# A change to a kernel

A Trainium2 kernel in raw Bass. Each change is traced through the code before it is run; then its result is given, and at the end why.

## The inputs

From the reference program:

~~~python
D_MODEL = 1024
BATCH = 1
SEQ = 256
DEPTH = 1
ATT_HEADS = 8
HEAD_DIM = 64
ATT_WIDTH = ATT_HEADS * HEAD_DIM
CONV_GROUPS = 8
CONV_WIDTH = D_MODEL - ATT_WIDTH
CONV_K = 3
FFN_CONV_K = 3
D_FF = 2816
Q_BLOCK = 128
RMS_EPS = 1e-6
IN_COLS = 3 * ATT_WIDTH + 3 * CONV_WIDTH + 2 * D_MODEL
IN_SPLITS = (ATT_WIDTH, 2 * ATT_WIDTH, 3 * ATT_WIDTH,
             3 * ATT_WIDTH + CONV_WIDTH, 3 * ATT_WIDTH + 2 * CONV_WIDTH,
             3 * ATT_WIDTH + 3 * CONV_WIDTH, 3 * ATT_WIDTH + 3 * CONV_WIDTH + D_MODEL)
GDN_HEADS = 8
GDN_DK = 128
GDN_DV = 128
GDN_CONV = 4
GDN_CHUNK = 64
FOX_HEADS = 8
FOX_DH = 128
FOX_BLOCK = 128
D_FF_2 = 4 * D_MODEL
EPS = 1e-6
GDN_QK_W = GDN_HEADS * GDN_DK
GDN_V_W = GDN_HEADS * GDN_DV
FOX_W = FOX_HEADS * FOX_DH
IN_SPLITS_2 = (GDN_QK_W, GDN_QK_W, GDN_V_W, GDN_V_W, GDN_HEADS, GDN_HEADS,
             FOX_W, FOX_W, FOX_W, FOX_HEADS, D_MODEL, D_MODEL)
N_IN = sum(IN_SPLITS_2)
_drawn_inputs = setup_inputs
def setup_inputs(seed=0):
    out = dict(first_inputs(seed))
    for name, value in second_inputs(seed + 1).items():
        if name != "x":
            out[name + "_2"] = value
    return out
def setup_inputs(seed=0):
    import zlib
    import numpy as np
    out = dict(_drawn_inputs(seed))
    spreads = {}
    factors = {'norm_mix_g_2': 7.848,
     'gdn_norm_g_2': 8.0,
     'fox_q_norm_g_2': 21.394,
     'fox_k_norm_g_2': 8.0,
     'norm_mlp_g_2': 16.811}
    for name, (base, spread) in spreads.items():
        noise = np.random.default_rng([zlib.crc32(name.encode()), seed]).standard_normal(out[name].shape)
        drawn = base * np.exp(spread * noise) if base else spread * noise
        out[name] = __import__('jax').numpy.asarray(drawn.astype(out[name].dtype))
    for name, factor in factors.items():
        out[name] = (out[name] * factor).astype(out[name].dtype)
    return out
~~~

## The kernel

This version passes the check below. Parts that the changes do not touch are left out, as marked.

~~~python
from contextlib import ExitStack
import concourse.bass as bass
from concourse import mybir
F32 = mybir.dt.float32
F32R = mybir.dt.float32r
ALU = mybir.AluOpType
ACT = mybir.ActivationFunctionType
AX = mybir.AxisListType.X
P = 128
T = 256
D = 1024
DC = D // P
NH = 8
# ... lines 14 to 33 left out
        self.sem, self.names = sem, names
    def __call__(self, name, n=0):
        return self.sem, n * len(self.names) + self.names.index(name) + 1
class Side:
    def __init__(self):
        self.now = []
    def add(self, work):
        self.now.append(work)
    def tick(self):
        for work in list(self.now):
            if next(work, self) is self:
                self.now.remove(work)
def decays_at(r):
    return 4 + 7 * r + 9 * (r == 3)
class Ticks:
    def __init__(self):
        self.now = 0
    def to(self, n):
        assert n >= self.now
        for _ in range(n - self.now):
# ... lines 54 to 69 stand in the diff
def two_blocks(nc, x, norm_mix_pre, w_in, conv_mix_w, w_att_branch, w_conv_branch, w_out, norm_mix_post,
               norm_ffn_pre, w_up, conv_ffn_w, w_down, norm_ffn_post, norm_mix_g_2, w_in_2, gdn_conv_w_2,
               gdn_a_log_2, gdn_dt_bias_2, gdn_norm_g_2, fox_q_norm_g_2, fox_k_norm_g_2, fox_f_bias_2,
               w_proj_gdn_2, w_proj_fox_2, w_out_2, norm_mlp_g_2, w_up_2, w_down_2, out):
    ctx = ExitStack()
    with ctx:
        base = 16640
        off = {"p": 0}
        def at(name, shape, o, dt=F32):
            return nc.alloc_sbuf_tensor_at(name, list(shape), dt, offset=base + int(o))
        def fixed(name, shape, dt=F32):
            n = 4
            for s in shape[1:]:
                n *= s
            t = at(name, shape, off["p"], dt)
            off["p"] += (n + 31) // 32 * 32
            return t
        def sem(name):
            return ctx.enter_context(nc.semaphore(name))
        def steps(name, *names):
            return Steps(sem(name), *names)
# ... lines 91 to 103 left out
        FG = fixed("fg", [P, 2, D])
        GP = fixed("gp", [P, D])
        ident = fixed("ident", [P, P])
# ... lines 107 to 158 left out
        gkq = reg("gkq", [P, 8, 2, T], 0)
# ... lines 160 to 168 left out
        CX = reg("CX", [NH, 2, T], 56.25)
        GR = reg("GR", [P, NH, T], 60, place=MOVES)
        CS = reg("CS", [P, NH, T], 68, place=MOVES)
        sums = nc.dram_tensor("sums", [2, NH, T], F32)
# ... lines 173 to 176 left out
        E0 = FG[:].rearrange("p a (h t) -> p (a h) t", t=T)
        E1 = GP[:].rearrange("p (h t) -> p h t", h=8)
        (G_g, G_beta, G_G, G_G2, G_cross, G_os, G_lf, G_sq, G_sk, G_D, G_Dd, G_rt) = (gv_[:, i, :, :] for i in range(12))
        G_gl, G_fac = G_os, G_lf
        last1 = reg("last1", [P, 8, 2, P], 24)
# ... lines 182 to 197 left out
        sgb = [reg(f"sgb{i}", [P, 2, T], 76 + 2 * i, place=MOVES) for i in range(2)]
        f2H = reg("f2H", [P, FC2, T], 0, F32R, place=STAYS)
        f2L = reg("f2L", [P, FC2, T], 32, F32R, place=STAYS)
        rr = [reg(f"rr{i}", [P, 2, T], 64 + 2 * i, place=STAYS) for i in range(3)]
        PS = [ctx.enter_context(nc.psum_tensor(f"ps{i}", [P, 512], F32)) for i in range(8)]
        def turn_of(n):
            return int(n > 0)
        def x2_part(t, a, h):
            return t[:, 4 * h:4 * h + 4, a * P:(a + 1) * P]
        def x2_ps(a, h):
            return PS[3 + 2 * a + h][:].rearrange("p (c t) -> p c t", c=4)
        def flat(ap):
            return ap.rearrange("p c t -> p (c t)")
        def mid(ap, n):
            return ap.unsqueeze(1).broadcast_to([ap.shape[0], n, ap.shape[1]])
        def last(ap, n):
            return ap.unsqueeze(2).broadcast_to([ap.shape[0], ap.shape[1], n])
        def e_of(r):
            hs = slice(4 * (r % 2), 4 * (r % 2) + 4)
            return E1[:, hs, :] if r >= 2 else E0[:, hs, 0:P]
        def sq_of(r):
            return Tm[:, r % 4 // 2, 4 * (r % 2):4 * (r % 2) + 4, :]
        def half_of(k, a, j):
            return gv[:, j, a] if k == 2 else gkq[:, j, k, a]
        def heads4(ap):
            return ap.rearrange("p (h t) -> p h t", h=4)
        ld_x = [sem(f"ld_x{a}") for a in range(2)]
        ld_r, ld_rows, ld_hb, ld_gp, ld_gn, ld_gsw, stored = (
            sem(n) for n in ("ld_r", "ld_rows", "ld_hb", "ld_gp", "ld_gn", "ld_gsw", "stored"))
        N_ROWS = 14
        raw = [sem(f"raw_in{i}") for i in range(NRAW)]
        raw_rest = sem("raw_in_rest")
        hi = steps("w_hi", "half")
        lo = steps("w_lo", "half")
        lop = steps("w_lo_pool", "half")
        mm = steps("mm_end", "part")
        cst = steps("constants", "id0", "id", "np", "on", "tri0", "tri", "mka0", "mka1", "mka", "uf0", "uf", "ui0", "ui1", "ui", *(f"uv{k}" for k in range(6)),
                    "ul0", "ul", "ob0", "ob", "mk0", "mk1", "mk", "ml0",
                    *(f"ml{i}{k}" for i in range(2) for k in "abc"), "mlh", "m0", "m1", "m2", "pp")
        nsq = steps("norm_sq", "sq")
        nrs = steps("norm_rstd", "var", "pow")
        nsc = steps("norm_scaled", "lo", "up")
        ntr = steps("norm_turned", "turn")
# ... lines 241 to 255 left out
        cva = steps("conv_act", "cc", "y0", "y1", "hi")
# ... lines 257 to 266 left out
        fca = steps("up_conv_act", "y0", "y1")
# ... lines 268 to 274 left out
        spe = steps("small_pe", "proj", "turn", "cum", "gs")
        sdv = steps("small_dve", "gst", "gsl", "gsm", "x1", "mx1", "sp1", "na", "g", "mx2", "sp2", "x2", "mx3", "sp3", "lf", "c1", "c2",
# ... lines 277 to 283 left out
        fnsq = steps("fqk_sq", "sq")
        fnr = steps("fqk_sum", "red")
        fnd = steps("fqk_scaled", "s")
        fnp = [steps("fq_rstd", "a", "b", "c"), steps("fk_rstd", "a", "b")]
        fnt = steps("fqk_turned", "t")
        fnk = steps("fqk_done", "fin")
        fvv = steps("fv_kept", "v")
        fox_pe = [steps(f"fox_pe{i}", "s", "t", "o") for i in range(2)]
        fox_act = [steps(f"fox_act{i}", "x0", "x1", "n0", "n1", "sT", "oh") for i in range(2)]
        fox_dve = [steps(f"fox_dve{i}", "b0", "b1", "mask", "r0", "r1", "rec", "ol") for i in range(2)]
        sums_out, sums_in, gates_in = (sem(n) for n in ("sums_out", "sums_in", "gates_in"))
        gca = steps("gdn_conv_act", "y0", "y1")
        gcd = steps("gdn_conv_dve", "y10", "y20", "y30", "y11", "y21", "y31")
        gsl = steps("gdn_silu", "k", "q", "v")
        gnt = steps("gdn_turned", "t")
        gns = steps("gdn_squared", "s")
        gnr = steps("gdn_summed", "r")
        gnd = steps("gdn_scale", "e", "i", "D")
        gnp = steps("gdn_root", "rt")
        gkk = steps("gdn_products", "p")
        gat = steps("gdn_decayed", "x", "y")
        blocks_out, blocks_in, inverses_out, inverses_in = (
            sem(n) for n in ("blocks_out", "blocks_in", "inverses_out", "inverses_in"))
        b16p = steps("blocks_start", "z", "i")
        b16 = steps("blocks_inverse", "m", "s")
        levels = range(len(LEVELS))
        ch_pe = [steps(f"chain_pe{i}", "tv", *(f"{k}{i}" for i in levels for k in ("t", "p", "y"))) for i in range(4)]
        ch_act = [steps(f"chain_act{i}", *(f"T{i}" for i in levels)) for i in range(4)]
        ch_dve = [steps(f"chain_dve{i}", "rv", *(f"{k}{i}" for i in levels for k in ("U", "Y"))) for i in range(4)]
        ch_start = [steps(f"chain_start{i}", "Y") for i in range(4)]
        so_pe = [steps(f"solve_pe{i}", "W0", "Z", "o0", "W1", "o1") for i in range(2)]
        so_act = [steps(f"solve_act{i}", "W0", "o0", "W1", "o1") for i in range(2)]
        so_dve = [steps(f"solve_dve{i}", "R1") for i in range(2)]
        onA = steps("o_sq", "sq")
        onD = steps("o_dve", "red", "s2", "os", "sc")
        onP = steps("o_pow", "fa")
        otp = steps("o_turned", "t")
        otd = steps("o_gated", "g", "lo")
        oth = steps("o_hi", "hi")
        gb = steps("gate_fox", "g")
        yb = steps("y_fox", "y")
# ... lines 325 to 502 left out
        def gpsimd(e):
# ... lines 504 to 519 left out
            def constants():
                memset(ident[:], 0.0)
                select(ident[:], ALU.not_equal, 1.0, 0, [[-1, P]], 1)
# ... lines 523 to 604 left out
            def decays():
                at = Ticks()
                for r in range(4):
                    yield from at.to(decays_at(r) + 5)
# ... lines 609 to 611 left out
                    signals(e.tensor_tensor(v, v, mid(UF[:], 4), ALU.mult), epl)
            def fox_norm(n):
                k, i, a = n // 4, n % 4, n % 2
                hs = slice(4 * (i // 2), 4 * (i // 2) + 4)
                sums, root = ((G_sq, G_sk)[k][:, a, hs], (G_D, G_Dd)[k][:, a, hs])
# ... lines 617 to 619 left out
                signals(e.tensor_scalar(sums, sums, 1.0 / 128, 1e-6, ALU.mult, ALU.add), fnp[k])
                in_turn()
                signals(e.tensor_tensor(root, sums, npow[:, 0:4], ALU.pow), fnp[k])
                if k == 0:
                    in_turn()
                    signals(e.tensor_scalar(root, root, 128 ** -0.5, None, ALU.mult), fnp[k])
            def gdn():
                at = Ticks()
                yield from at.to(8)
                for s in range(2):
                    e.wait_ge(*fox_dve[s]("ol", 3))
                in_turn()
                signals(e.memset(Y16[:], 0.0), b16p)
                in_turn()
                signals(e.memset(Y16[:].rearrange("p i j -> p (i j)")[:, 0::17], 1.0), b16p)
                yield from at.to(squares_at(3) + 4)
                e.wait_ge(*gnd("e"))
# ... lines 637 to 645 stand in the diff
                e.wait_ge(*onD("os", a))
                in_turn()
                signals(e.tensor_tensor(G_fac[:, a, :], G_os[:, a, :], npow[:, 0:8], ALU.pow), onP)
            constants()
            for a in range(2):
                rstd(nrs, a, ss[:, a:a + 1], nsq("sq", a))
            low(0)
            side.add(late_constants())
            for u in range(AHEAD1[0]):
                unit(u)
            low(BEHIND1[0])
            for a in range(2):
                post_rstd(0, a)
                e.wait_ge(*px("x", a))
                rstd(nrs, a, ss[:, a:a + 1], nsq("sq", 2 + a))
            for i in range(2, FC1):
                unit(U_UP + i)
# ... lines 663 to 698 left out
        def vector(e):
# ... lines 700 to 799 left out
            def conv_mix(i):
# ... lines 801 to 804 left out
                for j in range(2):
                    e.wait_ge(*cva(f"y{j}", i))
                    mac(cvy[:, j, 1:T], pp[:, j, 0:T - 1], wc(j, 1), cvy[:, j, 1:T]).then_inc(cvd.sem)
                    e.wait_ge(*cvd(f"y1{j}", i))
# ... lines 809 to 821 left out
            def up_conv(v, every=2):
                i = v // 2
                ps, dst, cbase = main_ps(U_UP + v), (ya, yg)[v % 2][i % 2], (CG["cfa"], CG["cfg"])[v % 2]
                for j in range(2):
                    for d in (1, 2):
                        c = cbase + FC1 * (2 - d) + 2 * i + j
                        e.wait_ge(*(fca("y1", v) if d == 1 else fcd(f"y1{j}", v)))
# ... lines 829 to 839 left out
            def small():
# ... lines 841 to 845 left out
                e.wait_ge(*spe("turn"))
# ... lines 847 to 854 left out
                e.tensor_tensor(G_g, gsm[:, :, 0:8], mid(hb[:, 0, :], 2), ALU.add).then_inc(sdv.sem)
# ... lines 856 to 862 left out
                e.tensor_tensor(G_g, G_G, mid(hb[:, 1, :], 2), ALU.mult).then_inc(sdv.sem)
# ... lines 864 to 867 left out
                e.tensor_tensor(gsm[:, :, 16:24], gsm[:, :, 16:24], mid(hb[:, 2, :], 2), ALU.add).then_inc(sdv.sem)
# ... lines 869 to 876 left out
                copy(CX[:, 1, :], PS[4][0:NH, 256:512]).then_inc(sdv.sem)
                e.tensor_scalar(CX[:, 0, :], PS[4][0:NH, 0:256], -1.0, None, ALU.mult).then_inc(sdv.sem)
# ... lines 879 to 881 left out
            def decays():
                at = Ticks()
                for r in range(4):
                    yield from at.to(decays_at(r))
# ... lines 886 to 894 left out
            def fox_norm(n):
                k, i, a = n // 4, n % 4, n % 2
                hs = slice(4 * (i // 2), 4 * (i // 2) + 4)
                sums, root = ((G_sq, G_sk)[k][:, a, hs], (G_D, G_Dd)[k][:, a, hs])
# ... lines 899 to 907 left out
            def fox_attention(s):
# ... lines 909 to 914 left out
                for i in range(4):
# ... lines 916 to 920 left out
                    for n, (u, v) in enumerate(halves):
                        e.scalar_tensor_tensor(sc[:, u:v], S[:, u:v], G_D[:, n, h:h + 1], CS[:, h, 0:v - u], ALU.mult, ALU.add
# ... lines 923 to 929 left out
                    e.wait_ge(*fox_act[s]("x1", i))
# ... lines 931 to 935 left out
            def gdn_conv(v):
                ps = main_ps(U_GK + v)
                c0 = CG["gdn"] + 8 * (1, 0, 2)[v // 4] + 2 * (v % 4)
                for j in range(2):
                    for d in (1, 2, 3):
                        c = c0 + j + 24 * (3 - d)
                        dst = half_of(v // 4, slice(d, T), 2 * (v % 4) + j)
                        e.wait_ge(*(gca("y1", v) if d == 1 else gcd(f"y{d - 1}{j}", v)))
                        mac(dst, ps[:, j * 256:j * 256 + T - d], COLS[:, c:c + 1], dst).then_inc(gcd.sem)
                    yield from pause(2)
            def gdn():
                at = Ticks()
                def summed(r):
                    a, hsl = r % 4 // 2, slice(4 * (r % 2), 4 * (r % 2) + 4)
                    e.wait_ge(*gns("s", r))
                    e.tensor_reduce(G_sk[:, a, hsl], sq_of(r), AX, ALU.add).then_inc(gnr.sem)
                for r in range(4):
                    yield from at.to(squares_at(r) + 2)
                    summed(r)
                e.wait_ge(*gnr("r", 3))
                e.tensor_scalar(G_sk, G_sk, 1e-6, None, ALU.add).then_inc(gnd.sem)
                e.wait_ge(*gnd("e"))
                e.reciprocal(G_D, G_sk).then_inc(gnd.sem)
                e.wait_ge(*gnd("i"))
                e.tensor_tensor(G_D, G_D, G_beta, ALU.mult).then_inc(gnd.sem)
                e.wait_ge(*gnd("D"))
                e.wait_ge(*ecr("c", 1))
                e.wait_ge(*epl("E", 3))
# ... lines 964 to 972 stand in the diff
                e.wait_ge(*b16p("i"))
                for m in range(15):
                    n, k = m + 1, 15 - m
                    t = T16[:, 0:n * k].rearrange("p (i j) -> p i j", i=n)
                    v = Y16[:, 0:n, n:16]
                    if m:
                        e.wait_ge(*b16("s", m - 1))
                    e.tensor_tensor(t, Y16[:, 0:n, m:n].broadcast_to([P, n, k]), U16[:, m:n, n:16].broadcast_to([P, n, k]), ALU.mult
                                    ).then_inc(b16.sem)
                    e.wait_ge(*b16("m", m))
                    e.tensor_tensor(v, v, t, ALU.subtract).then_inc(b16.sem)
                    if m % 2:
                        yield from at.to(INVERT + (m + 1) // 2)
                for c in range(4):
                    a, g = c // 2, c % 2
                    yield from at.to(START_Y + c)
                    e.wait_ge(inverses_in, 16)
                    e.wait_ge(*cst("m2"))
                    e.tensor_tensor(Yt[:, a, 4 * g:4 * g + 4, :].rearrange("p h (n j) -> p h n j", j=16),
                                    Yc[:, 8 * a + 4 * g:8 * a + 4 * g + 4, :].unsqueeze(2).broadcast_to([P, 4, 8, 16]),
                                    mid(M16[:], 4).rearrange("p h (n j) -> p h n j", j=16), ALU.mult).then_inc(ch_start[c].sem)
            def turned_v(c):
                a, g = c // 2, c % 2
                at = Ticks()
                yield from at.to(turn_v_at(c) + 2)
# ... lines 998 to 1001 left out
            def chain(c):
                a, g = c // 2, c % 2
                Y, Z = (v[:, a, 4 * g:4 * g + 4, :] for v in (Yt, Tm))
                B4 = heads4(PS[3 + c][:])
                own = PS[3 + c][:, 0:256].rearrange("p (h j) -> p h j", h=4)
                pe, me = ch_pe[c], ch_dve[c]
                at = Ticks()
                for i in levels:
                    yield from at.to(level_at(c, i) + 4)
                    e.wait_ge(*pe(f"p{i}"))
                    if i < LAST:
                        e.tensor_tensor(Z[:, :, LO_], own, mid(ML[:, i, 0:64], 4), ALU.mult).then_inc(me.sem)
                    else:
                        e.tensor_scalar(Z[UP_, :, LO_], B4[UP_, :, LO_], -1.0, None, ALU.mult).then_inc(me.sem)
                    yield from at.to(level_at(c, i) + 7)
                    e.wait_ge(*pe(f"y{i}"))
                    if i < LAST:
                        e.tensor_tensor(Y[LO_, :, LO_], Y[LO_, :, LO_], own[LO_], ALU.add)
                        e.tensor_tensor(Y[UP_, :, UP_], Y[UP_, :, UP_], own[UP_], ALU.add).then_inc(me.sem)
                    else:
# ... lines 1022 to 1035 stand in the diff
                os_, s2 = G_os[:, a, :], G_sq[:, a, :]
                e.wait_ge(*onA("sq", a))
                e.tensor_reduce(os_, Tm[:, a], AX, ALU.add).then_inc(onD.sem)
                e.tensor_scalar(s2, s2, 1e-6, 128e-6, ALU.add, ALU.mult).then_inc(onD.sem)
                e.wait_ge(*onD("s2", a))
                e.scalar_tensor_tensor(os_, os_, 1.0 / 128, s2, ALU.mult, ALU.add).then_inc(onD.sem)
                yield from pause(4)
                e.wait_ge(*onP("fa", a))
                e.tensor_tensor(oSv[:, a, :, :], oSv[:, a, :, :], last(G_fac[:, a, :], P), ALU.mult).then_inc(onD.sem)
            def o_turn():
                tmps = Tm[:, 0].rearrange("p h d -> p (h d)")
                for i in range(4):
                    tmp = tmps[:, (i % 2) * 512:(i % 2) * 512 + 512]
                    sl = slice(2 * i, 2 * i + 2)
                    e.wait_ge(*otp("t", i))
                    e.wait_ge(*gzs("g", i))
                    if i >= 2:
                        e.wait_ge(*oth("hi", i - 2))
# ... lines 1054 to 1264 left out
        def scalar(e):
# ... lines 1266 to 1311 left out
            def x_high(n, gcol, g):
                e.wait_ge(*ntr("turn", 4 * turn_of(n) + g))
# ... lines 1314 to 1365 left out
            def small():
                yield from pause(5)
                tmp, tmp2, tmp3 = (stt2[:, k:k + 2, :] for k in (0, 2, 4))
                e.wait_ge(*sdv("x1"))
# ... lines 1370 to 1397 left out
            def decays():
                e.wait_ge(*sdv("GG"))
                at = Ticks()
                for r in range(4):
                    yield from at.to(decays_at(r) + 3)
                    v = e_of(r)
                    e.wait_ge(*edv("d", r))
                    if r >= 2:
                        for j in range(4):
                            h = 4 * (r % 2) + j
                            for n in range(2):
                                k = e.activation(E0[:, h, P + 64 * n:P + 64 * n + 64],
# ... lines 1410 to 1459 left out
                e.activation(dst, dst, ACT.Silu).then_inc(gsl.sem)
            def gdn():
                at = Ticks()
                for r in range(8):
                    yield from at.to(squares_at(r) + 1)
                    e.wait_ge(*gnt("t", r))
                    if r >= 4:
                        e.wait_ge(*gnr("r", r - 4))
                    else:
                        for s in range(2):
                            e.wait_ge(*fox_dve[s]("ol", 3))
                    if r < 4:
                        e.activation(sq_of(r), heads4(PS[3 + r % 5][:]), ACT.Square).then_inc(gns.sem)
                    else:
                        for j in range(4):
                            h = 4 * (r % 2) + j
                            k = e.activation(sq_of(r)[:, j, :], PS[3 + r % 5][:, j * P:(j + 1) * P], ACT.Square,
                                             accum_out=G_sq[:, r % 4 // 2, h:h + 1])
                        k.then_inc(gns.sem)
                yield from at.to(BLOCKS_OUT)
                e.wait_ge(*gat("y", NH - 1))
                for a, src in enumerate((gkq[:, :, 0, 0:P], last1[:, :, 0, :])):
                    e.dma_start(blocks[8 * a:8 * a + 8, 0:P, :].rearrange("h s t -> s h t"), src).then_inc(blocks_out, 16)
                yield from at.to(BLOCKS_IN)
                e.wait_ge(blocks_out, 32)
                for s in range(2):
                    e.wait_ge(*fox_dve[s]("ol", 3))
                e.dma_start(U16[:], blocks[:].rearrange("a s t -> (a s t)").rearrange("(p x) -> p x", p=P)[:, 0:16 * P].rearrange(
                    "p (i t) -> p i t", t=P)[:, :, 0:16]).then_inc(blocks_in, 16)
                yield from at.to(INVERSES_OUT)
                e.wait_ge(*b16("s", 14))
                e.dma_start(inverses[:], Y16[:].rearrange("p i j -> p (i j)")).then_inc(inverses_out, 16)
                yield from at.to(INVERSES_IN)
                e.wait_ge(inverses_out, 16)
                e.dma_start(Yc[:], inverses[:].rearrange("p x -> (p x)").rearrange("(a s j) -> s a j", s=P, j=16)
                            ).then_inc(inverses_in, 16)
            def chain(c):
                a, g = c // 2, c % 2
                Z = Tm[:, a, 4 * g:4 * g + 4, :]
                at = Ticks()
                for i in levels:
                    yield from at.to(level_at(c, i) + 1)
                    e.wait_ge(*ch_pe[c](f"t{i}"))
                    q = slice(0, P) if i < LAST else LO_
                    copy(Z[q, :, q], heads4(PS[3 + c][:])[q, :, q]).then_inc(ch_act[c].sem)
            def solve(g):
                hsl = slice(4 * g, 4 * g + 4)
# ... lines 1507 to 1513 stand in the diff
                        copy(gv[:, hsl, a * P:(a + 1) * P], heads4(PS[3 + 2 * a + g][:])).then_inc(me.sem)
                    else:
                        copy(oSv[:, a, hsl, :], heads4(PS[3 + g][:])).then_inc(me.sem)
                        if g:
                            side.add(o_norm(a))
            def o_norm(a):
                yield from pause((3, 1)[a])
                for g in range(2):
                    e.wait_ge(*so_act[g](f"o{a}"))
                e.activation(Tm[:, a], oSv[:, a, :, :], ACT.Square).then_inc(onA.sem)
            def o_turn():
                tmps = Tm[:, 0].rearrange("p h d -> p (h d)")
                for i in range(4):
                    yield from pause(2)
                    e.wait_ge(*otd("g", i))
                    copy(flat(oaH[:, 2 * i:2 * i + 2, :]), tmps[:, (i % 2) * 512:(i % 2) * 512 + 512]).then_inc(oth.sem)
                    yield
# ... lines 1531 to 1695 left out
            def gdn_begins():
                silu(gkq[:, :, 0, :], 3)
                silu(gkq[:, :, 1, :], 7)
# ... lines 1699 to 1757 left out
        def tensor(e):
            side = Side()
            def turn(o, i):
                return e.transpose(o, i, ident[:])
            def mul(o, l, r, start=True, stop=True):
                return e.matmul(o, l, r, start=start, stop=stop, skip_group_check=True)
            def unit(u, xh, xl, x_hi=None, x_lo=None, fresh=False, by_parts=False, from_norm=False, at=None, begins=None):
                _, kc, mode, bank, k0, first, done = units[u]
# ... lines 1766 to 1784 left out
                for n, (c, q, j) in enumerate(order):
                    o = main_ps(u, c) if mode == "A" else main_ps(u)[:, c * 256:(c + 1) * 256]
                    use = bank + c if mode == "A" else bank
# ... lines 1788 to 1812 left out
            def part(u, a, xh, xl, x_hi, x_lo, at=None, begins=None):
                _, kc, _, bank, k0, first, done = units[u]
# ... lines 1815 to 1818 left out
                for n, (q, j) in enumerate(order):
                    if first and n == 0:
                        e.wait_ge(*frees[bank + a - MAIN])
# ... lines 1822 to 1855 left out
                    if (q, j) == (7, 1):
                        k.then_inc(mm.sem)
                    if n % 6 == 5:
                        side.tick()
                        if n // 6 + 1 == at:
                            begins()
            def first_up_turn(a):
                e.wait_ge(*upk("k", a))
                for j in range(2):
                    if a == 0:
                        e.wait_ge(*frees[units[U_UP + j][3] - MAIN])
                    for c in range(2):
                        k = turn(main_ps(U_UP + j)[:, c * 256 + a * P:c * 256 + (a + 1) * P],
                                 XS[:, a, j * 256 + c * P:j * 256 + (c + 1) * P])
                if a:
                    k.then_inc(upt.sem)
            def warm(n):
# ... lines 1873 to 1879 stand in the diff
                        b, j = 3 + c // 2, c % 2
                        if c in (0, 4):
                            e.wait_ge(*nsc(("lo", "up")[c // 4], 2 * n + a))
                        k = turn(PS[b][:, j * 256 + a * P:j * 256 + (a + 1) * P], XS[:, a, c * P:(c + 1) * P])
                        if a and j:
                            k.then_inc(ntr.sem)
            def x2_turn(n, a, h):
                e.wait_ge(*nsc(("lo", "up")[h], 2 * n + a))
                for c in range(4):
                    k = turn(x2_ps(a, h)[:, c, :], XS[:, a, (4 * h + c) * P:(4 * h + c + 1) * P])
                k.then_inc(x2t.sem)
            def x2_hi(n, a, q):
                return x2h("hi", 4 * (n - 1) + 2 * a + q // 4)
            def x2_lo(n, a, q):
                return x2l("lo", 4 * (n - 1) + 2 * a + q // 4)
            def x2_of():
                return (lambda a, q: x2_hi(2, a, q)), (lambda a, q: x2_lo(2, a, q))
            def turns_of_out2(i, a):
                e.wait_ge(*w2s("s", 2 * i + a))
                for c in range(4 * i, 4 * i + 4):
                    k = turn(PS[3 + c // 2][:, (c % 2) * 256 + a * P:(c % 2) * 256 + (a + 1) * P], XS[:, a, c * P:(c + 1) * P])
# ... lines 1901 to 1910 left out
            def rest_of_gains():
# ... lines 1912 to 1914 left out
                for src, n, c in ((R1, 47, 0), (R2, 66, 47), (R3, 66, 113), (R4, 96, 179)):
                    k = e.transpose(PS[7][:, c:c + n], src[0:n, :], ident[0:n, 0:n])
                k.then_inc(gn.sem)
                settle(6)
            def attention():
# ... lines 1920 to 1932 left out
                for i in range(4):
# ... lines 1934 to 1937 left out
                    for s in range(2):
                        C = PS[4 + 2 * s]
                        for n, sp_ in enumerate((spH, spL)):
                            mul(C[:, 0:384], TRI[:], sp_[:, s, :], n == 0, False)
                            k = mul(C[:, 128:256], ones[:], sp_[:, s, 256:384], False, n == 1)
# ... lines 1943 to 1950 left out
                    for s in range(2):
                        O, h = PS[7][64 * s:64 * s + 64, :], s + 2 * i
                        mul(O[:, 0:256], vS[:, 0, h * 64:(h + 1) * 64], d[:, s, 0:256], True, False)
                        k = mul(O[:, 128:256], vS[:, 1, h * 64:(h + 1) * 64], d[:, s, 256:384], False, True)
# ... lines 1955 to 1957 left out
            def small():
# ... lines 1959 to 1969 left out
                for a in range(2):
                    k = e.transpose(ps[:, 256 + 48 * a:304 + 48 * a], gst[:, a * P:(a + 1) * P], ident[0:48, 0:48])
# ... lines 1972 to 1975 left out
                mul(ps4[0:NH, 0:128], G_lf[:, 0, :], UF[:], True, True)
                mul(ps4[0:NH, 128:256], G_lf[:, 0, :], ones[:].bitcast(F32), True, False)
                mul(ps4[0:NH, 128:256], G_lf[:, 1, :], UF[:], False, True)
                for a in range(2):
                    k = mul(ps4[0:NH, 256 + a * P:256 + (a + 1) * P], G_g[:, a, :], UI[:])
# ... lines 1981 to 1985 left out
                mul(ps5[:, 0:16], UI[:], gg)
                mul(ps5[:, 16:32], UV[:], gg)
                mul(ps5[:, 32:40], UL[:], G_g[:, 0, :])
                mul(ps5[:, 40:48], UL[:], G_g[:, 0, :], True, False)
                mul(ps5[:, 40:48], ONE0[:], G_g[:, 1, :], False, True).then_inc(spe.sem)
            def fox_norm(n):
# ... lines 1992 to 1996 left out
                for j in range(4):
                    h = 4 * (i // 2) + j
                    t = turn(PS[6 + n % 2][:, j * P:(j + 1) * P], (fqm, fkm)[k][:, a, h * P:(h + 1) * P])
                t.then_inc(fnt.sem)
            def fox_attention(s):
# ... lines 2002 to 2004 left out
                for i in range(4):
# ... lines 2006 to 2011 left out
                    mul(S[:, 0:128], fqT[:, h, 0:128], fkT[:, h, 0, :])
                    mul(S[:, 128:384].rearrange("p (a d) -> p a d", a=2), fqT[:, h, 128:256], fkT[:, h]).then_inc(me.sem)
                    if s:
                        settle(7)
                    yield from pause(15)
                    e.wait_ge(*ac("n1", i))
                    for n in range(3):
                        k = turn(S[:, n * P:(n + 1) * P], sc[:, n * P:(n + 1) * P])
# ... lines 2020 to 2022 left out
                    e.wait_ge(*fvv("v", 2 * (h // 4) + 1))
                    if i:
                        e.wait_ge(*dv("ol", i - 1))
                    mul(O[:, 0:256], fvm[:, 0, h * P:(h + 1) * P], sT[s][:, 0:256], True, False)
                    mul(O[:, 128:256], fvm[:, 1, h * P:(h + 1) * P], sT[s][:, 256:384], False, True).then_inc(me.sem)
                    yield from pause(3)
            def gdn():
                at = Ticks()
                for r in range(8):
                    yield from at.to(squares_at(r))
                    a, g = r % 4 // 2, r % 2
                    e.wait_ge(*gsl(("k", "q")[r // 4]))
                    if r >= 5:
                        e.wait_ge(*gns("s", r - 5))
                    else:
                        for s in range(2):
                            e.wait_ge(*fox_dve[s]("ol", 3))
                    for j in range(4):
                        k = turn(PS[3 + r % 5][:, j * P:(j + 1) * P], gkq[:, 4 * g + j, r // 4, a * P:(a + 1) * P])
# ... lines 2042 to 2059 stand in the diff
                yield from at.to(turn_v_at(c))
                e.wait_ge(*gsl("v"))
                e.wait_ge(*gat("y", NH - 1))
# ... lines 2063 to 2068 stand in the diff
                o = [PS[3 + c][:, j * P:(j + 1) * P] for j in range(4)]
                own = [PS[3 + c][:, j * 64:(j + 1) * 64] for j in range(4)]
                AT = [last1[:, h, 0, :] if a else gkq[:, h, 0, 0:P] for h in hs]
                Y, Z = ([v[:, a, h, :] for h in hs] for v in (Yt, Tm))
                me, ac, dv = ch_pe[c], ch_act[c], ch_dve[c]
                def products(i, l, r):
                    for j in range(4):
                        if i < LAST:
                            for q in (LO_, UP_):
                                k = e.matmul(own[j][q], l[j][q, q if r is Z else LO_], r[j][q, q], start=True, stop=True)
                        elif r is Z:
                            k = e.matmul(o[j][UP_, LO_], l[j][LO_, UP_], r[j][LO_, LO_], start=True, stop=True)
                        else:
                            k = e.matmul(o[j][LO_, UP_], l[j][UP_, LO_], r[j][UP_, UP_], start=True, stop=True)
                    k.then_inc(me.sem)
                at = Ticks()
                for i in levels:
                    yield from at.to(level_at(c, i))
# ... lines 2087 to 2091 left out
                    for j in range(4):
                        if i < LAST:
                            k = turn(o[j], Y[j])
                        else:
                            k = e.transpose(o[j][LO_, LO_], Y[j][LO_, LO_], ident[LO_, LO_])
                    k.then_inc(me.sem)
                    yield from at.to(level_at(c, i) + 3)
                    e.wait_ge(*ac(f"T{i}"))
                    products(i, AT, Z)
                    yield from at.to(level_at(c, i) + 6)
                    e.wait_ge(*dv(f"U{i}"))
                    products(i, Z, Y)
            def solve(g):
                hs = range(4 * g, 4 * g + 4)
                me, ac, dv = so_pe[g], so_act[g], so_dve[g]
                at = Ticks()
                def products(b, *pairs):
                    for j, h in enumerate(hs):
                        for n, (l, r) in enumerate(pairs):
                            k = mul(PS[b][:, j * P:(j + 1) * P], l(h), r(h), n == 0, n == len(pairs) - 1)
# ... lines 2112 to 2133 stand in the diff
                    for j in range(2):
# ... lines 2135 to 2140 stand in the diff
            e.wait_ge(ld_r, 16)
            e.transpose(PS[7][:, 0:8], R1[0:8, :], ident[0:8, 0:8]).then_inc(gn.sem)
            norm(0)
            side.add(rest_of_gains())
            for i in range(4):
                unit(U_QK + i, XH, XL, **(x_of(0) if i == 0 else {}))
            for u in range(U_V, U_CV):
                unit(u, XH, XL)
            side.add(attention())
            for u in range(U_CV, U_GC):
                unit(u, XH, XL)
            for i in range(4):
                unit(U_GC + 2 * i, XH, XL)
                unit(U_GC + 2 * i + 1, ycH, ycL, lambda q: cva("hi", q // 2), lambda q: cvd("lo", q // 2))
            for i in range(4):
                unit(U_GA + i, XH, XL)
            for i in range(4):
                unit(U_YA + i, oH, oL, lambda q: att_act("oh", q), lambda q: att_low("ol", q))
# ... lines 2159 to 2198 left out
                    side.add(turned_v(c))
                for c in range(4):
                    side.add(chain(c))
                for g in range(2):
                    side.add(solve(g))
            for u in range(U_FV, U_GB):
                unit(u, XH, XL, at=6 if u == U_GK + 8 else None, begins=gdn_begins)
            for i in range(4):
                unit(U_GB + 2 * i, XH, XL)
                unit(U_GB + 2 * i + 1, obH, obL, lambda q: fox_act[q % 2]("oh", q // 2), lambda q: fox_dve[q % 2]("ol", q // 2))
            for u in range(U_GZ, U_YG):
                unit(u, XH, XL, at=5 if u == U_G2 + 1 else None, begins=lambda: side.add(o_turn()))
            for i in range(4):
                unit(U_YG + i, oaH, oaL, lambda q: oth("hi", q // 2), lambda q: otd("lo", q // 2))
            for i in range(4):
                unit(U_WO2 + i, mH, mL, lambda q: ygh("hi", q // 2), lambda q: ygd("lo", q // 2), fresh=i < 2)
                if i % 2:
# ... lines 2216 to 2221 stand in the diff
        block.sync(sync)
        block.scalar(scalar)
        block.vector(vector)
        block.gpsimd(gpsimd)
        block.tensor(tensor)
_INS = ["x", "norm_mix_pre", "w_in", "conv_mix_w", "w_att_branch", "w_conv_branch", "w_out", "norm_mix_post",
        "norm_ffn_pre", "w_up", "conv_ffn_w", "w_down", "norm_ffn_post", "norm_mix_g_2", "w_in_2", "gdn_conv_w_2",
        "gdn_a_log_2", "gdn_dt_bias_2", "gdn_norm_g_2", "fox_q_norm_g_2", "fox_k_norm_g_2", "fox_f_bias_2",
        "w_proj_gdn_2", "w_proj_fox_2", "w_out_2", "norm_mlp_g_2", "w_up_2", "w_down_2"]
def kernel(**inputs):
    import numpy as _np
    import concourse.bacc as _bacc
    from concourse.bass_utils import run_bass_kernel_spmd as _run
    nc = _bacc.Bacc("TRN2", target_bir_lowering=False, num_devices=1)
    arrays, args = {}, []
    for name in _INS:
        a = _np.ascontiguousarray(inputs[name])
# ... lines 2239 to 2244 left out
~~~

## The check

Each version is built for the chip and then run in the instruction-level simulator with its race detector on. The run must end, and the outputs must be finite and agree with the reference within bounds. A version can fail by a data race, a semaphore race, a deadlock, NaN or inf, wrong values, a read of memory that it has not written, or a refusal by the build. The simulator fills memory that was never written with NaN and refuses most reads of bytes that still belong to an earlier tile.

## Change 1, to the kernel above

~~~diff
--- before.py
+++ after.py
@@ -54,16 +54,15 @@
             yield
         self.now = n
 def squares_at(r):
-    return (9, 11, 14, 18)[r // 2]
+    return (9, 9, 14, 18)[r // 2]
 def head_at(h):
-    return 21 + h + h // 2
+    return 21 + 3 * (h // 2)
 BLOCKS_OUT, BLOCKS_IN, INVERT, INVERSES_OUT, INVERSES_IN, START_Y = 33, 40, 47, 55, 59, 65
 def turn_v_at(c):
-    return 54 + 4 * (c // 2)
+    return 54
 def level_at(c, i):
     return 75 + 9 * i
-def solve_at(g):
-    return 106 + 2 * g
+SOLVE = 105
 def pause(n):
     for _ in range(n):
         yield
@@ -637,9 +636,9 @@
                 in_turn()
                 signals(e.tensor_tensor(G_rt.rearrange("p a h -> p (a h)"), G_sk.rearrange("p a h -> p (a h)"), ppow[:], ALU.pow),
                         gnp)
-                yield from at.to(solve_at(1) + 5)
+                yield from at.to(SOLVE + 6)
                 side.add(o_norm(0))
-                yield from at.to(solve_at(1) + 11)
+                yield from at.to(SOLVE + 14)
                 side.add(o_norm(1))
             def o_norm(a):
                 yield from pause(4)
@@ -964,9 +963,9 @@
                 for h in range(NH):
                     yield from at.to(max(head_at(h) + 1, squares_at(7) + 3))
                     e.wait_ge(*gkk("p", h))
-                    e.scalar_tensor_tensor(gkq[:, h], PS[3 + h % 3][:].rearrange("p (k t) -> p k t", k=2), G_D[:, 0, h:h + 1],
+                    e.scalar_tensor_tensor(gkq[:, h], PS[3 + h % 4][:].rearrange("p (k t) -> p k t", k=2), G_D[:, 0, h:h + 1],
                                            mid(E0[:, h, :], 2), ALU.mult, ALU.mult).then_inc(gat.sem)
-                    e.scalar_tensor_tensor(last1[:, h], PS[6 + h % 2][:, 0:T].rearrange("p (k t) -> p k t", k=2), G_D[:, 1, h:h + 1],
+                    e.scalar_tensor_tensor(last1[:, h], PS[7][:, h % 2 * T:h % 2 * T + T].rearrange("p (k t) -> p k t", k=2), G_D[:, 1, h:h + 1],
                                            mid(E1[:, h, :], 2), ALU.mult, ALU.mult).then_inc(gat.sem)
                 yield from at.to(INVERT)
                 e.wait_ge(blocks_in, 16)
@@ -1022,14 +1021,14 @@
                         e.tensor_tensor(Y[LO_, :, UP_], Y[LO_, :, UP_], B4[LO_, :, UP_], ALU.add).then_inc(me.sem)
             def solve(g):
                 at = Ticks()
-                yield from at.to(solve_at(g) + 4)
+                yield from at.to(SOLVE + 5)
                 rest = gv[:, 4 * g:4 * g + 4, P:T]
                 e.wait_ge(*so_pe[g]("Z"))
                 e.tensor_tensor(rest, rest, heads4(PS[5 + g][:]), ALU.subtract).then_inc(so_dve[g].sem)
                 if g:
-                    yield from at.to(solve_at(g) + 5)
+                    yield from at.to(SOLVE + 6)
                     side.add(o_norm(0))
-                    yield from at.to(solve_at(g) + 11)
+                    yield from at.to(SOLVE + 14)
                     side.add(o_norm(1))
             def o_norm(a):
                 yield from pause((4, 2)[a])
@@ -1507,7 +1506,7 @@
                 pe, me = so_pe[g], so_act[g]
                 at = Ticks()
                 for k, step in enumerate(("W0", "o0", "W1", "o1")):
-                    yield from at.to(solve_at(g) + (1, 5, 7, 10)[k])
+                    yield from at.to(SOLVE + (1, 5, 9, 13)[k])
                     a = k // 2
                     e.wait_ge(*pe(step))
                     if step in ("W0", "W1"):
@@ -1873,7 +1872,7 @@
                 for _ in range(n):
                     mul(PS[7][:, 0:P], ident[:], ident[:])
             def settle(bank):
-                turn(PS[bank][:, 0:P], ident[:])
+                mul(PS[bank][:, 0:P], ident[0:64, :], ident[0:64, :])
             def norm(n):
                 for a in range(2):
                     for c in range(8):
@@ -2042,18 +2041,15 @@
                     k.then_inc(gnt.sem)
                 for h in range(NH):
                     yield from at.to(head_at(h))
-                    if h >= 3:
-                        e.wait_ge(*gat("x", h - 3))
+                    if h >= 4:
+                        e.wait_ge(*gat("x", h - 4))
                     else:
-                        e.wait_ge(*gns("s", 5 + h))
+                        e.wait_ge(*gns("s", (5, 6, 7, 7)[h]))
                     if h >= 2:
                         e.wait_ge(*gat("y", h - 2))
-                    e.matmul(PS[3 + h % 3][:], gkq[:, h, 0, 0:P], gkq[:, h].rearrange("p k t -> p (k t)"), start=True, stop=True)
-                    e.matmul(PS[6 + h % 2][:, 0:T].rearrange("p (k t) -> p k t", k=2), gkq[:, h, 0, P:T], gkq[:, h, :, P:T], start=True,
+                    e.matmul(PS[3 + h % 4][:], gkq[:, h, 0, 0:P], gkq[:, h].rearrange("p k t -> p (k t)"), start=True, stop=True)
+                    e.matmul(PS[7][:, h % 2 * T:h % 2 * T + T].rearrange("p (k t) -> p k t", k=2), gkq[:, h, 0, P:T], gkq[:, h, :, P:T], start=True,
                              stop=True).then_inc(gkk.sem)
-                yield
-                e.wait_ge(*gat("x", 5))
-                settle(5)
             def turned_v(c):
                 a, g = c // 2, c % 2
                 at = Ticks()
@@ -2063,6 +2059,8 @@
                 for j in range(4):
                     k = turn(PS[3 + c][:, j * P:(j + 1) * P], gv[:, 4 * g + j, a * P:(a + 1) * P])
                 k.then_inc(ch_pe[c].sem)
+                if c == 3:
+                    settle(7)
             def chain(c):
                 a, g = c // 2, c % 2
                 hs = range(4 * g, 4 * g + 4)
@@ -2112,22 +2110,21 @@
                     k.then_inc(me.sem)
                 def w(a):
                     return lambda h: gv[:, h, a * P:(a + 1) * P]
-                yield from at.to(solve_at(g))
+                yield from at.to(SOLVE)
                 for n in (g, g + 2):
                     e.wait_ge(*ch_dve[n]("Y2"))
                 products(3 + g, (lambda h: Yt[:, 0, h, :], w(0)))
-                yield from at.to(solve_at(g) + 3)
+                yield from at.to(SOLVE + 4)
                 e.wait_ge(*ac("W0"))
                 products(5 + g, (lambda h: gkq[:, h, 0, P:T], w(0)))
                 products(3 + g, (lambda h: gkq[:, h, 1, 0:P], w(0)))
-                yield from at.to(solve_at(g) + 6)
+                yield from at.to(SOLVE + 8)
                 e.wait_ge(*dv("R1"))
                 products(5 + g, (lambda h: Yt[:, 1, h, :], w(1)))
-                yield from at.to(solve_at(g) + 9)
+                yield from at.to(SOLVE + 12)
                 e.wait_ge(*ac("W1"))
                 products(3 + g, (lambda h: gkq[:, h, 1, P:T], w(0)), (lambda h: last1[:, h, 1, :], w(1)))
-                if g:
-                    settle(7)
+                settle(7)
             def o_turn():
                 e.wait_ge(*onD("sc", 1))
                 for i in range(4):
@@ -2135,6 +2132,7 @@
                         for a in range(2):
                             k = turn(PS[3 + i][:, j * 256 + a * P:j * 256 + (a + 1) * P], oSv[:, a, 2 * i + j, :])
                     k.then_inc(otp.sem)
+                settle(7)
                 yield
             e.wait_ge(*cst("id"))
             warm(WARM)
@@ -2216,6 +2214,8 @@
                     side.add(out2_turned(i // 2))
             for i in range(FC2 // 2):
                 unit(U_UP2 + i, XH, XL, **(x_of(3) if i == 0 else {}))
+                if i == 0:
+                    settle(7)
             for u in range(U_DN2, NU):
                 unit(u, f2H, f2L, lambda q: u2a("h", q // 2), lambda q: u2d("lo", q // 2))
         block = ctx.enter_context(nc.Block())
~~~

### Trace

1. The hunks in order.
- Timing constants: `squares_at` for r = 2, 3 moves from 11 to 9. `head_at` becomes 21, 21, 24, 24, 27, 27, 30, 30. `turn_v_at` is 54 for every c. `solve_at(g)` becomes `SOLVE = 105`.
- GpSimd `gdn`: the `o_norm` starts move to ticks 111 and 119.
- Vector `gdn`: the "x" read moves to `PS[3 + h % 4]`. The "y" read moves to `PS[7]`, columns `h % 2 * T` onward. The semaphores are `gkk` and `gat`.
- Vector `solve`: ticks 110, 111, 119.
- Scalar `solve`: ticks 106, 110, 114, 118.
- `settle`: a transpose becomes a matmul of `ident[0:64, :]` with itself into `PS[bank][:, 0:P]`.
- Tensor `gdn`: new banks, new waits on `gat` and `gns`. The closing `wait_ge(*gat("x", 5))` and `settle(5)` are removed.
- Tensor `turned_v`: `settle(7)` is added for c = 3.
- Tensor `solve`: ticks 105, 109, 113, 117. `settle(7)` now runs for both g.
- Tensor `o_turn`: `settle(7)` is added.
- Up-projection loop: `settle(7)` is added after i = 0.

2. Semaphore counts. `gat` has the names "x" and "y", so `gat("x", h)` is 2h+1 and `gat("y", h)` is 2h+2. Vector still increments it twice per head in that order. `gkk("p", h)` is h+1, with one increment per head on the second matmul. Each of these semaphores keeps one incrementing engine and its old totals.

3. Banks of the square turns. `PS[3 + r % 5]` for r = 0..7 gives banks 3, 4, 5, 6, 7, 3, 4, 5. The last Scalar reader of bank 3 is r = 5, of bank 4 r = 6, of bank 5 r = 7, of bank 6 r = 3 and of bank 7 r = 4. Does a head matmul overwrite a bank before its Square has read it?
- Head 0 writes banks 3 and 7 after `gns("s", 5)`, value 6, which counts r = 0..5.
- Head 1 writes bank 4 after `gns("s", 6)`.
- Head 2 writes bank 5 after `gns("s", 7)`.
- Head 3 writes bank 6 after `gns("s", 7)`, value 8, which includes r = 3.
All four banks are free of Scalar reads by then.

4. Reuse of the "x" banks. Head 4 writes bank 3 after `gat("x", 0)`, and head 7 writes bank 6 after `gat("x", 3)`. Each wait names the Vector read of that same bank four heads earlier. The in-place write of `gkq[:, h]` follows `gkk("p", h)`, as before. Closed by `e.wait_ge(*gat("x", h - 4))`.

5. The "y" region. Even heads use columns 0:256 of `PS[7]` and odd heads use columns 256:512. Each is 1 KiB of the 2 KiB bank, over all 128 partitions. Is reuse of the same bytes ordered? Head 2 waits on `gat("y", 0)`, value 2, before it rewrites 0:256, so the byte ranges are covered. Both matmuls carry `start=True, stop=True`, so clearing the written bits of the bank leaves the other half's data in place.

6. Are the two halves ordered against each other as a bank? The first trips run as follows.
- Tensor, head 0: waits `gns("s", 5)`, writes `PS[7][:, 0:256]`, and `gkk` reaches 1.
- Vector, head 0: `e.wait_ge(*gkk("p", h))` passes at 1. It reads `PS[3]`, then reads `PS[7][:, 0:256]` into `last1[:, 0]`.
- Tensor, head 1: waits only on `gns("s", 6)`, since `if h >= 2` skips the `gat("y")` wait. It writes `PS[4]` and then `PS[7][:, 256:512]`.
No wait links Vector's head-0 read of bank 7 to Tensor's head-1 write into bank 7, in either direction. Ticks fix the issue order within each engine only. The shared tick 21 for heads 0 and 1 does not make Vector wait for head 1.

7. A middle trip and the last. Head 2 waits on `gat("y", 0)` and writes 0:256, while Vector's head-1 read of 256:512 (`gat` value 4) may still be running. Head 7 waits on `gat("x", 3)` = 7 and `gat("y", 5)` = 12. It writes 256:512 while head 6's read of 0:256 (value 14) is unordered with it. Every neighbouring pair of heads has this gap. Before the change the halves alternated between `PS[6]` and `PS[7]`, so `h - 2` guarded a whole bank. The Trainium skill, page "PSUM — Partial Sum Buffer", states that a TensorE write and a VectorE read of one bank and quadrant collide even at disjoint columns, and that PSUM is to be guarded by bank rather than by address. This is an unordered bank conflict, present in the wait structure on every schedule.

8. The new `settle` operand. `ident[0:64, :]` is [64, 128] fp32 in SBUF from partition 0 on both sides, so K = 64 and M = 128, with output [128, 128] in PSUM. The shapes agree. `ident` is written by `constants()`, and Tensor waits on `cst("id")` before `warm`. The earlier calls `settle(6)` and the `settle(7)` in `fox_attention` write the same bytes as before. Their results are discarded.

9. `settle(7)` in `turned_v(3)`. It follows `e.wait_ge(*gat("y", NH - 1))`, value 16, so all Vector reads of bank 7 from step 5 are complete. The removed `gat("x", 5)` wait (11) guarded only `settle(5)` and is subsumed by that 16. The c values write banks 3..6, which are distinct, so a common tick of 54 is harmless.

10. `solve` at common ticks. g = 0 uses banks 3 and 5, and g = 1 uses banks 4 and 6. On Tensor, W0 is at 105, Z and o0 at 109, W1 at 113 and o1 at 117. Scalar consumes at 106, 110, 114 and 118, and Vector's R1 is at 110. For each g the order of increments matches the step names. Could the order form a cycle? W1 waits on R1, which waits on Z, issued earlier. Scalar's `o_norm(0)` is added at its tick 110 and pauses 3, and it waits on its own earlier "o0" copies. Vector's `o_norm(0)` comes after both R1 steps. No cycle shows in the printed lines. The o1 write to bank 3+g waits on `ac("W1")`, value 3, which counts the "o0" copy.

11. The remaining `settle(7)` calls. In `solve`, `o_turn` and after `U_UP2`, no printed line has Scalar or Vector touching bank 7 at that time. The bank that `main_ps` selects and the body of `out2_turned` are left out, so those calls are not settled here. All of them come after the head loop in any case.

12. `squares_at` at 9 for r = 0..3. Tensor's turns go to banks 3..6, Scalar follows at tick 10 and Vector at 11. The `sq_of(r)` regions are distinct for r = 0..3, and r ≥ 4 still waits on `gnr("r", r - 4)`. Whether `gsl("k")` is issued in time is unchanged, since r = 0 already waited for it at tick 9.

13. Weighing. The build has no visible ground to refuse, and the semaphore counts and byte-level reuse close. The first fault met is step 6: Vector's read of `PS[7][:, 0:256]` for head 0 against Tensor's write of `PS[7][:, 256:512]` for head 1, repeated through head 7. The remaining doubt is whether the detector tracks PSUM by bank or only by byte. The check names bank conflicts among data races, so the forecast is a data race on bank 7 in the GDN head loop.

Verdict before the run: it fails with a data race (chance of passing: 17 in 100).

### Result

The version failed with a data race.

~~~text
PsumBankConflict: PSUM bank conflict (core 0): DVE READ(ps7) and the earlier PE WRITE(ps7) both use PSUM bank 7, partitions 0-31, and nothing orders them: the earlier instruction is PE instruction #3648 and engine DVE is only synchronized with PE instructions through #3646.
Prior Instruction I-8596 :  PE Matmult out=[dt.float32@ps7_set+256:[[512, 128], [1, 256]]] in=[dt.float32@gkq_124_set+640:[[4096, 128], [256, 2], [1, 128]], dt.float32@gkq_124_set+640:[[4096, 128], [1, 128]]] start_tensor_calc=True stop_tensor_calc=True tile_size=(128, 128) tile_position=(0, 0)  update:S[gdn_products]++1
Current Instruction I-3109 : DVE TensorScalarPtr out=[dt.float32@last1_142_set:[[2048, 128], [1, 256]]] in=[dt.float32@ps7_set:[[512, 128], [1, 256]], dt.float32@gv__83_set+152:[[192, 128], [1, 1]], dt.float32@gp_69_set:[[1024, 128], [0, 2], [1, 128]]] op0=AluOpType.mult reverse0=False op1=AluOpType.mult reverse1=False apply_transpose=False is_tensor_scalar_addr=False is_scalar_tensor_tensor=True is_tensor_tensor_scan=False negate_second_output=False  update:S[gdn_decayed]++1
~~~

## Trying a fix

Steps 6 and 7 found this. DVE's read, `ps7_set` into `last1_142_set`, is head 0; PE #3648, writing `ps7_set+256`, is head 1, while `gkk("p", 0)` covers PE only through #3646. The repair tried here sets both orders: pair written before reading, pair read before rewriting.

~~~diff
--- before.py
+++ after.py
@@ -963,5 +963,5 @@
                 for h in range(NH):
                     yield from at.to(max(head_at(h) + 1, squares_at(7) + 3))
-                    e.wait_ge(*gkk("p", h))
+                    e.wait_ge(*gkk("p", h // 2 * 2 + 1))
                     e.scalar_tensor_tensor(gkq[:, h], PS[3 + h % 4][:].rearrange("p (k t) -> p k t", k=2), G_D[:, 0, h:h + 1],
                                            mid(E0[:, h, :], 2), ALU.mult, ALU.mult).then_inc(gat.sem)
@@ -2047,5 +2047,5 @@
                         e.wait_ge(*gns("s", (5, 6, 7, 7)[h]))
                     if h >= 2:
-                        e.wait_ge(*gat("y", h - 2))
+                        e.wait_ge(*gat("y", h // 2 * 2 - 1))
                     e.matmul(PS[3 + h % 4][:], gkq[:, h, 0, 0:P], gkq[:, h].rearrange("p k t -> p (k t)"), start=True, stop=True)
                     e.matmul(PS[7][:, h % 2 * T:h % 2 * T + T].rearrange("p (k t) -> p k t", k=2), gkq[:, h, 0, P:T], gkq[:, h, :, P:T], start=True,
~~~

Vector waits for counts 2, 4, 6, 8 of `gkk`, so both halves of bank 7 are written before either is read. Tensor waits for counts 4, 8, 12 of `gat` before the next pair. No wait inside a pair needs a read of that pair, so no cycle arises. The x banks keep their guards. The main remaining risk is a fault hidden so far, most likely around the added `settle(7)` calls or the common `SOLVE` ticks. Chance of passing: 77 in 100.

The patched version passed the check.

The run confirms the cure in the simulator; the patched version was not run on a chip. The changed `gkk` and `gat` waits order bank 7 both ways and keep the banks, ticks and `settle` calls. They give up overlap inside a pair: Vector's even-head reads, that of the "x" bank included, now wait for the odd head's products. The odd head's two changed waits repeat what the even head's already ensured. The hunks were not tested singly.

## Why change 1 failed

The rule is in the message and in the Trainium skill, page "PSUM — Partial Sum Buffer": two engines on one bank and quadrant collide even at disjoint columns. On a chip an overlap raises `PSUM_COLLISION` and the reader mostly gets wrong data, so the harm is real (not run on a chip). Before the change, `PS[6 + h % 2]` gave neighbouring heads separate banks, so `gat("y", h - 2)` guarded a whole bank.

The trace in hindsight. The trace's forecast was right. Step 6 decided it by finding no wait in either direction; step 7 supplied the bank rule. A sentence of step 13 is false: the check as printed lists a data race and does not name bank conflicts among data races; only the message shows that a bank conflict is reported. The doubt in step 13, whether PSUM is tracked by bank or by byte, is settled: the message reports a conflict on disjoint columns. Step 11 rested on left-out lines (`main_ps`, `out2_turned`) and said so; the patched version leaves those `settle(7)` calls alone and passed, which settles them for the simulator only.

To carry over. When a change packs matmul outputs into parts of one PSUM bank, take every write of that bank with every read of it by another engine that shares a 32-partition quadrant. Check that each such pair is ordered one way or the other, whichever columns the two touch.
